# A change to a kernel

A Trainium2 kernel in raw Bass. Each change is traced through the code before it is run; then its result is given, and at the end why.

## The inputs

From the reference program:

~~~python
D_MODEL = 1024
BATCH = 1
SEQ = 256
DEPTH = 1
DEC_BATCH = 1
DEC_SEQ = 1024
PAST_LEN = 512
GRID_W = 64
HEAD_DIM = 128
N_HEADS = D_MODEL // HEAD_DIM
N_KV_HEADS = N_HEADS // 4
Q_BLOCK = 128
ROPE_THETA = 10000.0
ATTN_W = N_HEADS * HEAD_DIM
KV_W = N_KV_HEADS * HEAD_DIM
POOL_WINDOWS = (2, 4, 8, 16)
POOL_GROUPS = len(POOL_WINDOWS)
POOL_W = D_MODEL // 2
POOL_GC = POOL_W // POOL_GROUPS
IN_W = ATTN_W + 2 * KV_W + POOL_W + 2 * D_MODEL
N_EXP_GROUPS = 4
EXP_PER_GROUP = 4
N_EXPERTS = N_EXP_GROUPS * EXP_PER_GROUP
TOP_K = 2
D_EXPERT = 256
EPS = 1e-6
kernel_name = "hybrid_diffusion_prefix_gqa_pool_hiermoe_step"
_drawn_inputs = setup_inputs
def setup_inputs(seed: int = 0) -> dict:
    key = jax.random.key(seed)
    ks = jax.random.split(key, 26)
    f32 = jnp.float32
    nrm = lambda k, shape, s: jax.random.normal(k, shape, f32) * s
    return {
        'x_prompt': nrm(ks[0], (BATCH, SEQ, D_MODEL), 1.0),
        'x_sample': nrm(ks[1], (DEC_BATCH, DEC_SEQ, D_MODEL), 1.0),
        'cache_k': nrm(ks[2], (DEC_BATCH, DEPTH, PAST_LEN, N_KV_HEADS, HEAD_DIM), 1.0),
        'cache_v': nrm(ks[3], (DEC_BATCH, DEPTH, PAST_LEN, N_KV_HEADS, HEAD_DIM), 1.0),
        'c': nrm(ks[4], (DEC_BATCH, D_MODEL), 1.0),
        'c_ctx': nrm(ks[5], (D_MODEL,), 1.0),
        'norm1_g': 1.0 + nrm(ks[6], (DEPTH, D_MODEL), 0.02),
        'norm2_g': 1.0 + nrm(ks[7], (DEPTH, D_MODEL), 0.02),
        'w_ada': nrm(ks[8], (DEPTH, D_MODEL, 6 * D_MODEL), 0.5 * D_MODEL ** -0.5),
        'b_ada': nrm(ks[9], (DEPTH, 6 * D_MODEL), 0.02),
        'w_in': nrm(ks[10], (DEPTH, D_MODEL, IN_W), D_MODEL ** -0.5),
        'q_norm_g': 1.0 + nrm(ks[11], (DEPTH, HEAD_DIM), 0.02),
        'k_norm_g': 1.0 + nrm(ks[12], (DEPTH, HEAD_DIM), 0.02),
        'w_pool': nrm(ks[13], (DEPTH, POOL_GROUPS, POOL_GC, POOL_GC), POOL_GC ** -0.5),
        'pool_scale': 1.0 + nrm(ks[14], (DEPTH, POOL_W), 0.02),
        'w_branch_a': nrm(ks[15], (DEPTH, ATTN_W, D_MODEL), ATTN_W ** -0.5),
        'w_branch_b': nrm(ks[16], (DEPTH, POOL_W, D_MODEL), POOL_W ** -0.5),
        'w_out': nrm(ks[17], (DEPTH, D_MODEL, D_MODEL), D_MODEL ** -0.5),
        'w_router_group': nrm(ks[18], (DEPTH, D_MODEL, N_EXP_GROUPS), D_MODEL ** -0.5),
        'w_router_expert': nrm(ks[19], (DEPTH, D_MODEL, N_EXPERTS), D_MODEL ** -0.5),
        'w_exp_gate': nrm(ks[20], (DEPTH, N_EXPERTS, D_MODEL, D_EXPERT), D_MODEL ** -0.5),
        'w_exp_up': nrm(ks[21], (DEPTH, N_EXPERTS, D_MODEL, D_EXPERT), D_MODEL ** -0.5),
        'w_exp_down': nrm(ks[22], (DEPTH, N_EXPERTS, D_EXPERT, D_MODEL), D_EXPERT ** -0.5),
        'final_norm_g': 1.0 + nrm(ks[23], (D_MODEL,), 0.02),
    }
def setup_inputs(seed=0):
    import zlib
    import numpy as np
    out = dict(_drawn_inputs(seed))
    spreads = {}
    factors = {'cache_k': 8.0,
     'cache_v': 8.0,
     'norm1_g': 2.887,
     'norm2_g': 5.567,
     'q_norm_g': 8.0,
     'k_norm_g': 3.092,
     'pool_scale': 8.0,
     'final_norm_g': 2.902}
    for name, (base, spread) in spreads.items():
        noise = np.random.default_rng([zlib.crc32(name.encode()), seed]).standard_normal(out[name].shape)
        drawn = base * np.exp(spread * noise) if base else spread * noise
        out[name] = __import__('jax').numpy.asarray(drawn.astype(out[name].dtype))
    for name, factor in factors.items():
        out[name] = (out[name] * factor).astype(out[name].dtype)
    return out
~~~

## The kernel

This version passes the check below. Parts that the changes do not touch are left out, as marked.

~~~python
from collections import namedtuple
from contextlib import ExitStack
import numpy as np
import concourse.bass as bass
from concourse import mybir
ALU = mybir.AluOpType
ACT = mybir.ActivationFunctionType
AX = mybir.AxisListType
F32 = mybir.dt.float32
F32R = mybir.dt.float32r
I32 = mybir.dt.int32
P = 128
D = 1024
CTX, LAT, PAST = 256, 1024, 512
TOK = CTX + LAT
TILES = TOK // P
CTX_TILES = CTX // P
KC = D // P
HEADS, KV, HD = 8, 2, 128
# ... lines 20 to 23 left out
EG, EPG, NE, FE = 4, 4, 16, 256
# ... lines 25 to 28 left out
QUAD = 32
# ... lines 30 to 36 left out
HOME, T = 2, 108
FILLS = -(-TOK // T)
HOMES = HOME * NE
WHOLE = float(3 << 22)
SPARE = max(min(k * -(-(TOK - HOME * T) // T), (2 * TOK - (HOME * T - T + 1) * k) // T) for k in range(1, NE + 1))
SLOTS = HOMES + SPARE
# ... lines 43 to 46 left out
    def step(self, ins):
        ins.then_inc(self.sem, 1)
        self.n += 1
        self.eng.wait_ge(self.sem, self.extra + self.n)
# ... lines 51 to 55 left out
def build(nc, io, last_block=99):
    with ExitStack() as ctx:
        base = (nc.sbuf_base + 31) // 32 * 32
        def at(name, shape, dt, off):
            return nc.alloc_sbuf_tensor_at(name, shape, dt, offset=base + off)
# ... lines 61 to 65 left out
        KB = 1024
        RA, RHL, RKV, RW, RS, RC = 0, 40 * KB, 120 * KB, 176 * KB, 200 * KB, 205 * KB
        psum = ctx.enter_context(nc.psum_tensor("psum", [P, 4096], F32))
# ... lines 69 to 73 left out
        ident = small("ident", [P, P])
# ... lines 75 to 86 left out
        rstd = small("rstd", [P, TILES])
        rt = small("rt", [P, TILES])
# ... lines 89 to 127 left out
        sq = [at(f"sq{j}", [P, TOK], F32, RKV + (40 + 5 * j) * KB) for j in range(2)]
# ... lines 129 to 159 left out
        AUX = (3072, 3584)
# ... lines 161 to 173 left out
        with nc.Block() as block:
# ... lines 175 to 457 left out
            def _(act):
# ... lines 459 to 479 left out
                def split(n, j):
                    act.wait_ge(s["w_in0"], 16 * (n + 1))
                    act.wait_ge(s[f"mm{j}"], n)
                    nc.scalar.copy(w_hi[j][:], w_raw[:, :, j * P:(j + 1) * P]).then_inc(s[f"w_hi{j}"], 1)
# ... lines 484 to 528 left out
                def q_sums_out():
# ... lines 530 to 532 left out
                    turned = psum[:, AUX[1]:AUX[1] + 3 * P].rearrange("p (r c h) -> p c r h", c=4, h=QUAD)
                    nc.scalar.copy(q_ss[:, 0:6, :].rearrange("p (c r) h -> p c r h", r=3), turned[:, 0:2, :, 0:HEADS]).then_inc(s["qs_in"], 1)
                    nc.scalar.copy(q_ss[:, 6:10, :].rearrange("p (c r) h -> p c r h", r=2), turned[:, 2:4, 0:2, 0:HEADS]).then_inc(s["qs_in"], 1)
                def root(n, j):
                    act.wait_ge(s["ss_mm"], 2 * n + j + 1)
                    act.wait_ge(s["rs_mm"], j)
                    nc.scalar.activation(rt[:], psum[:, par_sets[j] + TOK:par_sets[j] + TOK + TILES], ACT.Sqrt,
                                         bias=eps[:], scale=1.0 / HD).then_inc(s["rt_sq"], 1)
# ... lines 541 to 570 left out
                def short_exp(z):
                    act.wait_ge(s["s_neg_max"], z + 1)
                    act.wait_ge(s["s_turned"], 2 * z)
                    for g in range(GRP):
                        nc.scalar.activation(sprob[:, g, :], psum[:, AUX[0] + CTX * g:AUX[0] + CTX * (g + 1)], ACT.Exp,
                                             bias=short_nmax[:, g:g + 1], scale=q_tab[:, z % 2, z // 2, 0, g:g + 1], accum_out=short_sum[:, g:g + 1]).then_inc(s["s_exped"], 1)
# ... lines 577 to 616 left out
            def _(pool):
                def split(n, j):
                    pool.wait_ge(s[f"w_hi{j}"], n + 1)
                    nc.gpsimd.tensor_tensor(w_lo[j][:], w_raw[:, :, j * P:(j + 1) * P], w_hi[j][:], ALU.subtract).then_inc(s[f"w_lo{j}"], 1)
# ... lines 621 to 662 left out
            def _(dve):
# ... lines 664 to 832 left out
                with dve.Fori(0, Q_PAIRS) as i:
                    own.enter(i, 12)
                    for j in range(2):
# ... lines 836 to 838 left out
                        dve.sem_inc(s["q_fin"], 1)
                    own.leave(Q_PAIRS)
                for j in range(2):
                    norm_rope(4, j, kraw[j][:], lambda a, b: kraw[j][a:b, CTX:TOK])
                    dve.sem_inc(s["k_fin"], 1)
# ... lines 844 to 853 left out
                def short_norm(z):
                    dve.wait_ge(s["s_exped"], GRP * (z + 1))
                    own.step(nc.vector.reciprocal(short_inv[:], short_sum[:]))
                    nc.vector.tensor_tensor(sprob[:], sprob[:], short_inv[:].unsqueeze(2).broadcast_to([P, GRP, CTX]), ALU.mult).then_inc(s["s_normed"], 1)
# ... lines 858 to 896 left out
        merged = at("merged", [P, KC, TOK], F32, RA)
# ... lines 898 to 903 left out
        x1 = at("x1", [P, TILES, D], F32, RHL)
# ... lines 905 to 911 stand in the diff
        w_scaled = at("w_scaled", [P, 2, KC, QUAD], F32, RS)
# ... lines 913 to 917 left out
        logits = at("logits", [P, TILES, NR], F32, RHL + 43 * KB)
        for n in ("b_hi b_lo a_hi a_lo wo_hi wo_lo at_hi at_lo pl_hi pl_lo rows_ps rows_r rows_st mmB mmA b_out a_out a_in0 a_in1 ga_in merged last "
                  "mh ml mmO o_gated o_x1 sq rt turned x1T parts parts_r logit cst_ps consts wr w_scaled casts h2 h2_st0 h2_st1").split():
            s["m_" + n] = sem("b3_" + n)
        b_in = [sem(f"b3_b_in{q}") for q in range(4)]
        landed = [sem(f"b3_landed{t}") for t in range(TILES)]
        GB_IN, WO_IN = 16, 32
        X_IN = [48] * KC + [16] * (TILES - KC)
        Y_IN = [n + 16 for n in X_IN]
# ... lines 927 to 931 left out
        def row_of(name, q):
            a = 2 * ROW_AT[name]
            return io["rows"][a:a + 2 * KC, :].rearrange("(c q) n -> q c n", q=2)[q:q + 1].broadcast_to([P, KC, P])
# ... lines 935 to 960 left out
        def over_units(eng, prologue, step, epilogue, own=None, per=0, merge_weights=lambda: None):
# ... lines 962 to 1027 left out
        id_sum = routed("id_sum", [P, HOMES])
        trash = routed("trash", [P, HOMES])
        assert r_at[0] <= RC
        k_at = [RHL + 56 * KB]
        def kept(name, shape, dt):
            k_at[0] += (4 * int(np.prod(shape[1:])) + 31) // 32 * 32
            return at(name, shape, dt, k_at[0] - (4 * int(np.prod(shape[1:])) + 31) // 32 * 32)
        ids = kept("ids", [P, SLOTS], I32)
# ... lines 1036 to 1042 stand in the diff
        n_tiles, ends = (kept(n, [P, NE], F32) for n in ("n_tiles", "ends"))
        assert k_at[0] <= RHL + 60 * KB
# ... lines 1045 to 1049 left out
        for n in "g_max e_sum e_dif e_w mask ranks onehot ids_ps weights_ps rows dve_c".split():
# ... lines 1051 to 1058 left out
        xT = [at(f"xT{q}", [P, KC, 4 * T], F32R, (RW + 8 * KB, RHL + 60 * KB)[q]) for q in range(2)]
        yst = [at(f"yst{j}", [P, D], F32, RHL + (40 + 4 * j) * KB) for j in range(2)]
        yst_last = at("yst_last", [P, D], F32, RA + 36 * KB)
        gu_x, gu_s = ([at(f"{n}{c}", [P, 2, 2 * T], F32, RHL + o * KB + 1728 * c) for c in range(2)] for n, o in (("gu_x", 74), ("gu_s", 48)))
        sig, hid = ([at(f"{n}{c}", [P, 2 * T], F32, RHL + o * KB + 896 * c) for c in range(2)] for n, o in (("sig", 52), ("hid", 54)))
        hid_hi = [at(f"hid_hi{q}", [P, 2, 2 * T], F32R, (RS + 2 * KB, RHL + 78 * KB)[q]) for q in range(2)]
        hid_lo = [at(f"hid_lo{q}", [P, 2, 2 * T], F32R, (RW + 22 * KB, RS)[q]) for q in range(2)]
        x_s = at("x_s", [P, KC, T], F32, RW + 8 * KB)
        sig_s, hid_s = (at(n, [P, 2, P], F32, RHL + o * KB) for n, o in (("sig_s", 48), ("hid_s", 49)))
        hidT_s = at("hidT_s", [P, 2, T], F32, RHL + 50 * KB)
        x_row = [kept(f"x_row{j}", [P, 1], I32) for j in range(2)]
        y_row = [kept(f"y_row{j}", [P, 1], I32) for j in range(2)]
        w_gu = io["w_gu"].rearrange("(e p) (c k n) -> e p c k n", p=P, k=KC, n=2 * P)
        w_dn = io["w_dn"].rearrange("(e p) (k n) -> e p k n", p=P, n=D)
        XT_PS, GU_PS, HT_PS, Y_PS = 2048, ((0, 512), (1024, 1536)), 1024, 3072
        def at_start(e, r):
            return isinstance(e, int) and e < 2 and r
        def turned_at(o):
# ... lines 1077 to 1087 stand in the diff
        def over_experts(eng, step, own=None, per=0):
            step(0, 0)
# ... lines 1090 to 1099 left out
        def last_rows(e, r):
            return not more(e, 1) and r == 1
        def later(e, n):
            return not isinstance(e, int) or e >= n
        def more(e, n):
            return not isinstance(e, int) or e + n < NE
# ... lines 1106 to 1109 left out
        def if_spare(eng, body):
            n = eng.value_load(n_spare[0:1, 0:1], min_val=0, max_val=SPARE)
# ... lines 1112 to 1124 stand in the diff
            def _(sp):
                sp.dma_start(io["gates"][2 * GATE_PAIRS], gst_late[0][:]).then_inc(s["c_st"], 16)
# ... lines 1127 to 1129 left out
                sp.wait_ge(s["a_scored"], 3 * GRP)
                for q in range(4):
# ... lines 1132 to 1140 stand in the diff
                for k in range(2, 4):
                    sp.dma_start(pool_raw[k][:], io["poolT"][k]).then_inc(loaded[k], 16)
                def load_gb(c):
                    sp.wait_ge(s["m_at_hi"], c + 1)
                    sp.wait_ge(s["m_at_lo"], c + 1)
                    sp.dma_start(merged[:, c, :], io["gates"][KC + c]).then_inc(landed[c], 16)
# ... lines 1147 to 1159 left out
                def load_wo(k):
                    sp.dma_start(wo_raw[k][:], io["w_out"][k]).then_inc(landed[k], 16)
                def load_x(t):
                    sp.dma_start(x1[:, t, :], io["x"][t]).then_inc(landed[t], 16)
                def load_row(name, dst, q):
                    sp.dma_start(dst[q][:], row_of(name, q)).then_inc(row_in[name, q], 16)
# ... lines 1166 to 1171 stand in the diff
                load_b(4)
# ... lines 1173 to 1213 left out
                for t in range(TILES):
# ... lines 1215 to 1219 left out
                                sp.dma_start(gu_raw[e][:, c], w_gu[e:e + 1, :, c].rearrange("o p k n -> p (o k) n")).then_inc(s[f"e_gu_in{e}{c}"], 16)
# ... lines 1221 to 1226 stand in the diff
                def load_dn(e, q):
                    sp.wait_ge(s["e_down"], 2 * e - 2)
                    sp.dma_start(dn_raw[q][:], w_dn[bass.ds(e, 1)].rearrange("o p k n -> p (o k) n")).then_inc(s[f"e_dn_in{q}"], 16)
                def step(e, q):
                    if more(e, 2):
                        load_gu(e + 2, q, 0)
                        load_gu(e + 2, q, 1)
                    if later(e, 1) and more(e, 1):
                        load_dn(e + 1, 1 - q)
                sp.wait_ge(s["r_rows"], 5)
                for q in range(2):
# ... lines 1238 to 1252 stand in the diff
                def split(x, w=None):
                    if not isinstance(x.u, int) or x.u > 1:
                        pool.wait_ge(s["a_scored"], 12 * x.u - 12)
                    if w:
                        pool.wait_ge(s["a_t_lo1"], uses(w, 1) + 1)
                    q = qT[:, x.kv * GRP:(x.kv + 1) * GRP, bass.ds(x.tok, P)]
                    pass_wait(pool)
                    nc.gpsimd.tensor_copy(q_hi[x.par][:], q).then_inc(s["a_q_hi_r"], 1)
                    pool.wait_ge(s["a_q_hi_r"], x.u)
                    if w:
                        pool.wait_ge(s["a_t_lo1"], uses(w, 2) + 1)
                    pass_wait(pool)
                    nc.gpsimd.tensor_copy(q_row[x.par][:], rows_of_q(x)).then_inc(s["a_q_row"], 1)
                    pass_wait(pool)
                    nc.gpsimd.tensor_tensor(q_lo[x.par][:], q, q_hi[x.par][:], ALU.subtract).then_inc(s["a_q_lo_r"], 1)
                def step(w, x, n, second=False):
                    if n is not None:
                        split(n, w)
# ... lines 1271 to 1275 left out
                for j in range(2):
                    pool.wait_ge(s["r_rows"], j + 1)
                    pass_wait(pool)
                    nc.gpsimd.indirect_dma_start(xg[j][0:T, :], None, io["h2d"], bass.IndirectOffsetOnAxis(x_row[j][0:T, :], 0)).then_inc(s[f"e_xg{j}"], 16)
# ... lines 1280 to 1287 left out
                def add_y(e, r):
                    if not last_rows(e, r):
                        pool.wait_ge(s["e_y"], 2 * e + r + 1)
                    rows, at_row = (yst_last, x_row[1]) if last_rows(e, r) else (yst[r], y_row[r])
                    own.step(nc.gpsimd.tensor_copy(at_row[0:T, :], out_ids[0:T, bass.ds(2 * e + r, 1)]))
                    if last_rows(e, r):
                        pool.wait_ge(s["e_y"], 2 * e + r + 1)
                    pass_wait(pool)
                    nc.gpsimd.indirect_dma_start(io["y_sum"], bass.IndirectOffsetOnAxis(at_row[0:T, :], 0), rows[0:T, :], None,
                                                 bounds_check=TOK - 1, oob_is_err=False, compute_op=ALU.add).then_inc(s["e_xg1" if last_rows(e, r) else f"e_y_st{r}"], 16)
                def step(e, q):
                    if more(e, 2):
                        load_x(e + 2, 0)
                        load_x(e + 2, 1)
                    if later(e, 1):
                        add_y(e - 1, 0)
                        add_y(e - 1, 1)
                pool.wait_ge(s["a_fill"], 16 * TILES)
                pool.wait_ge(s["r_rows"], 4)
# ... lines 1307 to 1316 left out
                def body():
                    pool.wait_ge(s["e_down"], 2 * NE)
                    nc.gpsimd.dma_start(route[:], io["route"]).then_inc(s["o_in"], 16)
                    pool.wait_ge(s["r_rows"], 6)
# ... lines 1321 to 1339 left out
                pool.sem_inc(s["f_all"], 1)
            @block.tensor
            def _(pe):
# ... lines 1343 to 1404 left out
                def step(w, x, n, second=False):
                    for g in range(GRP):
                        block_(w, g)
                        if g < GRP - 1:
                            head(x, g + 1)
                    if n is not None:
                        head(n, 0)
                    tail(w)
# ... lines 1413 to 1576 left out
                def gate_up(e, q, c):
# ... lines 1578 to 1584 left out
                    else:
                        pe.wait_ge(s["r_rows"], 5)
# ... lines 1587 to 1595 left out
                def down(e, q, r):
# ... lines 1597 to 1601 left out
                    if later(e, 1) and o:
                        pe.wait_ge(s["e_y"], 2 * e + r)
                    elif r and o:
                        pe.wait_ge(s["e_y"], 1)
# ... lines 1606 to 1610 left out
                    mm.then_inc(s["e_down"], 1)
                def step(e, q):
                    if later(e, 2) and more(e, 1):
                        turn(e + 1, 0)
                    gate_up(e, q, 0)
                    if not later(e, 2):
                        turn(e + 1, 0)
                    if later(e, 1):
                        down(e - 1, 1 - q, 0)
                    if more(e, 1):
                        turn(e + 1, 1)
                    gate_up(e, q, 1)
                    if later(e, 1):
                        down(e - 1, 1 - q, 1)
# ... lines 1625 to 1631 left out
                def body():
                    pe.wait_ge(s["r_onehot"], 5)
                    pe.wait_ge(s["e_y"], 2 * NE)
# ... lines 1635 to 1640 left out
                    with pe.Fori(0, SPARE) as i:
# ... lines 1642 to 1651 left out
                        for c in range(2):
                            mm = pe.transpose(psum[:, HT_PS + c * T:HT_PS + (c + 1) * T], hid_s[0:T, c, :], ident[0:T, 0:T])
                        mm.then_inc(s["o_hid_turned"], 1)
                        pe.wait_ge(s["o_hidT"], i + 1)
                        for h in range(2):
                            for c in range(2):
                                mm = pe.matmul(psum[0:T, Y_PS + 512 * h:Y_PS + 512 * (h + 1)], hidT_s[:, c, :], dn_raw[0][:, c, 512 * h:512 * (h + 1)],
# ... lines 1659 to 1685 stand in the diff
                    if g == 0 and (not isinstance(x.u, int) or x.u > 1):
# ... lines 1687 to 1690 left out
                    nc.scalar.activation(prob[x.par][:, g, 0:x.keys], psum[:, scores_at(x, g):scores_at(x, g) + x.keys], ACT.Exp, bias=nmax[:, x.par, g:g + 1],
                                         scale=q_row[x.par][:, 0, g:g + 1], accum_out=esum[:, x.par, g:g + 1]).then_inc(s["a_exped"], 1)
# ... lines 1693 to 1703 left out
                def step(w, x, n, second=False):
                    for g in range(GRP):
                        high(w, 3 * g + 1)
                        high(w, 3 * g + 2)
                        if g < GRP - 1:
                            high(w, 3 * g + 3)
                            head(x, g + 1)
                        if second:
                            v_high(1, g)
                    row(w)
                    if n is not None:
                        head(n, 0)
                    high(x, 0)
                def prologue():
                    act.sem_inc(s["a_row"], 1)
# ... lines 1719 to 1760 left out
                for c in range(KC):
                    act.wait_ge(landed[c], WO_IN)
# ... lines 1763 to 1775 left out
                for t in range(TILES):
# ... lines 1777 to 1780 left out
                    nc.scalar.activation(h2[t % 2][:], x1[:, t, :], ACT.Square, accum_out=ssq[:, t:t + 1]).then_inc(s["m_sq"], 1)
                    act.wait_ge(s["m_sq"], t + 1)
                    nc.scalar.activation(rstd[:, t:t + 1], ssq[:, t:t + 1], ACT.Sqrt, bias=eps[:], scale=1.0 / D).then_inc(s["m_rt"], 1)
# ... lines 1784 to 1800 left out
                def x_high(e, q, r):
                    act.wait_ge(s["e_turned"], 2 * e + r + 1)
                    if later(e, 2):
                        act.wait_ge(s["e_gu"], 2 * e - 2)
                    nc.scalar.copy(xT[q][:, :, r * T:(r + 1) * T].rearrange("p (b k) t -> p b k t", b=2),
                                   turned_at(Y_PS if at_start(e, r) else XT_PS)).then_inc(s["e_x_hi"], 1)
# ... lines 1807 to 1812 left out
                def from_low(e, c):
# ... lines 1814 to 1816 left out
                    nc.scalar.copy(gu_x[c][:], products(c)[:, :, 2 * T:4 * T]).then_inc(s["e_gu_x"], 1)
                def sigmoid(e, c):
                    act.wait_ge(s["e_gu_s"], 2 * e + c + 1)
                    if later(e, 1):
                        act.wait_ge(s["e_hid"], 2 * e + c - 1)
                    nc.scalar.activation(sig[c][:], gu_s[c][:, 0, :], ACT.Sigmoid).then_inc(s["e_sig"], 1)
                def hidden_high(e, q, c):
                    act.wait_ge(s["e_hid"], 2 * e + c + 1)
# ... lines 1825 to 1865 stand in the diff
                        nc.scalar.copy(x_s[:].rearrange("p (b k) t -> p b k t", b=2), x_turned).then_inc(s["o_xT"], 1)
                        act.wait_ge(s["o_gu"], i + 1)
                        nc.scalar.activation(sig_s[0:T], gate, ACT.Sigmoid).then_inc(s["o_sig"], 1)
# ... lines 1869 to 1884 stand in the diff
                        nc.scalar.activation(rstd[:, t - 1:t + 1], ssq[:, t - 1:t + 1], ACT.Sqrt, bias=eps[:], scale=1.0 / D).then_inc(s["f_rt"], 1)
            @block.vector
            def _(dve):
# ... lines 1888 to 1899 left out
                def low(x, c):
                    b, g = c % 3, c // 3
                    dve.wait_ge(s[f"a_t_hi{b}"], uses(x, g) + 1)
                    nc.vector.tensor_tensor(pT_lo[b][g % 2][:], psum[:, TP + 512 * b:TP + 512 * b + 512], pT_hi[b][g % 2][:],
                                            ALU.subtract).then_inc(s[f"a_t_lo{b}"], 1)
# ... lines 1905 to 1914 left out
                def v_low(kv, g):
                    v = split_rows(kv, g)
                    dve.wait_ge(s["a_v_hi"], GRP * kv + g + 1)
                    nc.vector.tensor_tensor(v_lo[v], vals[v], v_hi[v], ALU.subtract).then_inc(s["a_v_lo"], 1)
                def step(w, x, n, second=False):
                    for g in range(GRP):
                        low(w, 3 * g + 1)
                        if g < GRP - 1:
                            head(x, g + 1)
                        elif n is not None:
                            head(n, 0)
                        low(w, 3 * g + 2)
                        if g < GRP - 1:
                            low(w, 3 * g + 3)
                        if second:
                            v_low(1, g)
                    inverse_sums(x)
                    out(w)
                    low(x, 0)
# ... lines 1934 to 1942 left out
                def pool_low(k):
                    dve.wait_ge(s["m_pl_hi"], k + 1)
                    nc.vector.tensor_tensor(pool_lo[:, k, :], pool_raw[k][:], pool_hi[:, k, :], ALU.subtract).then_inc(s["m_pl_lo"], 1)
# ... lines 1946 to 1953 left out
                def merge_weights():
                    for q in range(2):
                        dve.wait_ge(s["m_b_hi"], q + 1)
                        nc.vector.tensor_tensor(wb_lo[q][:], wb_raw[q][:], wb_hi[q][:], ALU.subtract).then_inc(s["m_b_lo"], 1)
# ... lines 1958 to 1991 left out
                def gated(c, g, w):
# ... lines 1993 to 2050 left out
                def choose(a, b):
# ... lines 2052 to 2084 left out
                    dve.sem_inc(s["r_e_dif"], 1)
# ... lines 2086 to 2089 left out
                def home_rows(a, b):
# ... lines 2091 to 2102 left out
                    for c in range(2):
# ... lines 2104 to 2106 left out
                        if part or c:
                            dve.sem_inc(s["r_onehot"], 1)
# ... lines 2109 to 2137 left out
                for j in range(2):
                    ts(x_row[j][0:T, :], psum[0:T, IDS + j:IDS + j + 1], -1.0, 0.0, ALU.add, ALU.max).then_inc(s["r_rows"], 1)
                own.step(nc.vector.tensor_copy(id_sum[0:T, :], psum[0:T, IDS:IDS + HOMES]))
                dve.sem_inc(s["r_rows"], 1)
# ... lines 2142 to 2152 left out
                own.step(ts(ids[0:T, 0:HOMES], id_sum[0:T, :], -1.0, 0.0, ALU.add, ALU.max))
                own.step(nc.vector.tensor_copy(ranks[:, EARLY:TILES], rank))
                dve.wait_ge(s["r_ranks"], 3)
                count_ps = psum[:, COUNTS:COUNTS + TILES * NE].rearrange("p (t e) -> p e t", e=NE)
                own.step(nc.vector.reduce_sum(count[:], count_ps, AX.X))
# ... lines 2158 to 2163 stand in the diff
                    own.step(nc.vector.reduce_sum(n_tiles[:], fills[:], AX.X))
                    own.step(tt(sums[:], tabs["upto"].rearrange("p (e f) -> p e f", f=NE), n_tiles[:].unsqueeze(1).broadcast_to([P, NE, NE]), ALU.mult))
                    own.step(nc.vector.reduce_sum(ends[:], sums[:], AX.X))
                    own.step(nc.vector.tensor_copy(n_spare[:], ends[:, NE - 1:NE]))
# ... lines 2168 to 2173 stand in the diff
                    dve.wait_ge(s["e_x_hi"], 2 * e + r + 1)
                    hi, lo = (xT[q][:, :, (r + d) * T:(r + d + 1) * T].rearrange("p (b k) t -> p b k t", b=2) for d in (0, 2))
                    tt(lo, turned_at(Y_PS if at_start(e, r) else XT_PS), hi, ALU.subtract).then_inc(s["e_x_lo"], 1)
                def gu_low(e, q, c):
                    dve.wait_ge(s["e_gu_hi"], 2 * e + c + 1)
                    tt(gu_lo[q][:, c], gu_raw[q][:, c], gu_hi[q][:, c], ALU.subtract).then_inc(s["e_gu_lo"], 1)
                def dn_low(e, q):
                    dve.wait_ge(s["e_dn_hi"], e + 1)
                    tt(dn_lo[q][:], dn_raw[q][:], dn_hi[q][:], ALU.subtract).then_inc(s["e_dn_lo"], 1)
                def hidden(e, c):
# ... lines 2184 to 2186 left out
                    tt(gu_s[c][:], products(c)[:, :, 0:2 * T], gu_x[c][:], ALU.add).then_inc(s["e_gu_s"], 1)
                    dve.wait_ge(s["e_gu_s"], 2 * e + c + 1)
                    tt(gu_s[c][:, 1, :], gu_s[c][:, 1, :], gu_s[c][:, 0, :], ALU.mult).then_inc(s["e_prod"], 1)
                    dve.wait_ge(s["e_sig"], 2 * e + c + 1)
                    dve.wait_ge(s["e_prod"], 2 * e + c + 1)
                    if later(e, 1):
                        dve.wait_ge(s["e_hid_lo"], 2 * e + c - 1)
                    tt(hid[c][:], gu_s[c][:, 1, :], sig[c][:], ALU.mult).then_inc(s["e_hid"], 1)
# ... lines 2195 to 2200 stand in the diff
                    if more(e, 1):
                        gu_low(e + 1, 1 - q, 0)
                    if not later(e, 1):
                        x_low(1, 1, 0)
# ... lines 2205 to 2210 stand in the diff
                        gu_low(e + 1, 1 - q, 1)
                    else:
# ... lines 2213 to 2218 stand in the diff
                x_low(0, 0, 0)
                x_low(0, 0, 1)
# ... lines 2221 to 2226 stand in the diff
                    own.step(tt(starts[:], ends[:], n_tiles[:], ALU.subtract))
                    own.step(ts(starts[:], starts[:], float(HOMES - HOME), None, ALU.add))
# ... lines 2229 to 2253 left out
                    dve.sem_inc(s["r_onehot"], 1)
# ... lines 2255 to 2257 left out
                    own.step(ts(owner[:], owner[:], float(NE - 1), float(P), ALU.min, ALU.mult))
                    own.step(tt(owner[:], owner[:], tabs["row"].broadcast_to([P, SPARE]), ALU.add))
                    own.step(nc.vector.tensor_copy(wrow[:], owner[:]))
                    dve.wait_ge(s["r_ids_ps"], 2)
                    own.step(nc.vector.tensor_copy(id_sum[0:T, 0:SPARE], psum[0:T, IDS_S:IDS_S + SPARE]))
                    own.step(ts(ids[0:T, HOMES:SLOTS], id_sum[0:T, 0:SPARE], -1.0, 0.0, ALU.add, ALU.max))
                    own.step(nc.vector.scalar_tensor_tensor(trash[0:T, 0:SPARE], id_sum[0:T, 0:SPARE], 0.0, tabs["trash"][0:T, HOMES:SLOTS], ALU.is_equal, ALU.mult))
# ... lines 2265 to 2270 stand in the diff
                        dve.wait_ge(s["o_sig"], i + 1)
# ... lines 2272 to 2283 stand in the diff
                def finish(t):
                    r, a, b = rstd[:, t:t + 2], nsq[:, t:t + 2], ntmp[:, t:t + 2]
                    dve.wait_ge(s["f_sq"], t + 2)
                    own.step(ts(a, ssq[:, t:t + 2], 1.0 / D, EPS, ALU.mult, ALU.add))
                    dve.wait_ge(s["f_rt"], t // 2 + 1)
                    own.step(nc.vector.reciprocal(r, r))
                    own.step(nc.vector.scalar_tensor_tensor(b, r, -0.5, a, ALU.mult, ALU.mult))
# ... lines 2291 to 2310 stand in the diff
ROUTE_W = sum(w for _, w in ROUTE_TABLES)
# ... lines 2312 to 2377 left out
    io = {name: nc.dram_tensor("in_" + name, a.shape, f32, kind="ExternalInput").ap() for name, a in arrays.items()}
    for name, shape in (("y", (TOK, D)), ("out_k", (KV, HD, CTX)), ("out_v", (KV, HD, CTX))):
        io[name] = nc.dram_tensor(name, shape, f32, kind="ExternalOutput").ap()
    for name, shape in (("gates", (2 * KC, P, TOK)), ("poolT", (4, P, TOK)), ("rows", (14 * KC, P)), ("csd", (2, D)), ("h2d", (TOK, D)), ("y_sum", (TOK, D))):
        io[name] = nc.dram_tensor(name, shape, f32).ap()
# ... lines 2383 to 2386 left out
~~~

## The check

Each version is built for the chip and then run in the instruction-level simulator with its race detector on. The run must end, and the outputs must be finite and agree with the reference within bounds. A version can fail by a data race, a semaphore race, a deadlock, NaN or inf, wrong values, a read of memory that it has not written, or a refusal by the build. The simulator fills memory that was never written with NaN and refuses most reads of bytes that still belong to an earlier tile.

## Change 1, to the kernel above

~~~diff
--- before.py
+++ after.py
@@ -905,7 +905,9 @@
         gt1_row, m2_row, sh2_row = ([at(f"{n}{q}", [P, KC, P], F32, RHL + (o + 4 * q) * KB) for q in range(2)]
                                     for n, o in (("gt1_row", 40), ("m2_row", 48), ("sh2_row", 56)))
         h2 = [at(f"h2_{j}", [P, D], F32, RHL + (64 + 4 * j) * KB) for j in range(2)]
-        gt2_row = [at(f"gt2_row{q}", [P, KC, P], F32, RA + (16 + 4 * q) * KB) for q in range(2)]
+        gt2_row = [at(f"gt2_row{q}", [P, KC, P], F32, o) for q, o in enumerate((RA + 16 * KB, RHL + 8 * KB))]
+        gt2_lat = at("gt2_lat", [P, D], F32, RHL + 8 * KB)
+        gate_w = [at(f"gate_w{j}", [P, D], F32, RHL + (12 + 4 * j) * KB) for j in range(2)]
         x1T = at("x1T", [P, KC, P], F32, RHL + 72 * KB)
         route = at("route", [P, ROUTE_W], F32, RHL + 76 * KB)
         w_route = at("w_route", [P, KC, NR], F32, RHL + 79 * KB + 256)
@@ -1036,7 +1038,7 @@
         wrow = kept("wrow", [P, SPARE], I32)
         n_spare = kept("n_spare", [P, 1], I32)
         out_ids = kept("out_ids", [P, SLOTS], I32)
-        w_slot = kept("w_slot", [P, SLOTS], F32)
+        w_slot, w_lat, w_ctx = (kept(n, [P, SLOTS], F32) for n in ("w_slot", "w_lat", "w_ctx"))
         w_top = kept("w_top", [P, 2, TILES], F32)
         chosen = kept("chosen", [P, 2, TILES, NE], F32)
         ranks = kept("ranks", [P, TILES, NE], F32)
@@ -1077,11 +1079,11 @@
             return psum[:, o:o + 1024].rearrange("p (b n) -> p b n", n=512)[:, :, 0:4 * T].rearrange("p b (k t) -> p b k t", t=T)
         x_turned = turned_at(XT_PS)
         for n in ("pool_c xg0 xg1 turned x_hi x_lo gu_in00 gu_in01 gu_in10 gu_in11 dn_in0 dn_in1 gu_hi gu_lo dn_hi dn_lo "
-                  "gu gu_x gu_s prod sig hid hid_hi hid_lo down y y_st0 y_st1").split():
+                  "gu gu_x gu_s prod sig hid hid_hi hid_lo down gate_in gate_w y y_st0 y_st1").split():
             s["e_" + n] = sem("b5_" + n)
         for n in "rows final all".split():
             s["f_" + n] = sem("b6_" + n)
-        for n in "pool_c in turned xT gu sig hid_s hid hid_turned hidT down y y_st".split():
+        for n in "pool_c in turned xT gu sig hid_s hid hid_turned hidT gate_w down y y_st".split():
             s["o_" + n] = sem("b5b_" + n)
         def products(c):
             return psum[:, GU_PS[c][0]:GU_PS[c][0] + 1024].rearrange("p (h n) -> p h n", n=512)
@@ -1112,13 +1114,11 @@
             with eng.If(n > 0):
                 body()
         y = [at(f"y_{t}", [P, D], F32, RKV + 4 * t * KB) for t in range(TILES)]
-        BY_PE = (0, 1, 2, 3, 4, 6, 8)
-        BY_DVE = [t for t in range(TILES) if t not in BY_PE]
         def total(t):
-            return psum[:, 1024 * (BY_PE.index(t) % 4):1024 * (BY_PE.index(t) % 4) + D] if t in BY_PE else x1[:, t, :]
+            return x1[:, t, :] if t < CTX_TILES else y[t][:]
         final_g = at("final_g", [P, D], F32, RA + 24 * KB)
         junk = [at(f"junk{j}", [P, D], F32, RA + (28 + 4 * j) * KB) for j in range(2)]
-        for n in "clear gated sum summed sq rt normed st dve_c".split():
+        for n in "gated summed sq rt normed st dve_c".split():
             s["f_" + n] = sem("b6_" + n)
         with nc.Block() as block:
             @block.sync
@@ -1132,9 +1132,9 @@
                     sp.dma_start(wb_raw[q][:], io["w_merge_b"][q]).then_inc(b_in[q], 16)
                 sp.dma_start(pool_raw[1][:], io["poolT"][1]).then_inc(loaded[1], 16)
                 sp.wait_ge(s["a_zero"], 1)
-                for t in range(TILES):
+                for t in range(CTX_TILES):
                     sp.dma_start(io["y_sum"][t * P:(t + 1) * P, :], stage[:, 0:D]).then_inc(s["a_fill"], 16)
-                sp.wait_ge(s["a_fill"], 16 * TILES)
+                sp.wait_ge(s["a_fill"], 16 * CTX_TILES)
                 sp.dma_start(pool_raw[0][:], io["poolT"][0]).then_inc(loaded[0], 16)
                 for b in range(3):
                     sp.wait_ge(s[f"a_turned{b}"], GRP * 15)
@@ -1166,6 +1166,8 @@
                 def store_h2(t):
                     sp.wait_ge(s["m_h2"], t + 1)
                     sp.dma_start(io["h2d"][t * P:(t + 1) * P, :], h2[t % 2][:]).then_inc(s[f"m_h2_st{t % 2}"], 16)
+                    if t >= CTX_TILES:
+                        sp.dma_start(io["y_sum"][t * P:(t + 1) * P, :], x1[:, t, :]).then_inc(s["a_fill"], 16)
                 load_gb(0)
                 load_gb(1)
                 load_gb(2)
@@ -1221,6 +1223,8 @@
                     store_h2(t)
                 for j in range(2):
                     sp.wait_ge(s[f"m_h2_st{j}"], 8 * TILES)
+                sp.wait_ge(s["a_fill"], 16 * TILES)
+                sp.dma_start(gt2_row[1][:], row_of("gt2", 1)).then_inc(s["e_gate_in"], 16)
                 def load_gu(e, q, c):
                     sp.wait_ge(s["e_gu"], 2 * e + c - 3)
                     sp.dma_start(gu_raw[q][:, c], w_gu[bass.ds(e, 1), :, c].rearrange("o p k n -> p (o k) n")).then_inc(s[f"e_gu_in{q}{c}"], 16)
@@ -1238,15 +1242,14 @@
                     sp.dma_start(dn_raw[q][:], w_dn[q:q + 1].rearrange("o p k n -> p (o k) n")).then_inc(s[f"e_dn_in{q}"], 16)
                 over_experts(sp, step)
                 sp.wait_ge(s["e_gu"], 2 * NE)
-                for q in range(2):
-                    sp.dma_start(gt2_row[q][:], row_of("gt2", q)).then_inc(s["f_rows"], 16)
+                sp.dma_start(gt2_row[0][:], row_of("gt2", 0)).then_inc(s["f_rows"], 16)
                 sp.dma_start(final_g[:], io["final_g"].broadcast_to([P, D])).then_inc(s["f_final"], 16)
                 sp.wait_ge(s["f_all"], 1)
                 for t in range(TILES):
                     sp.dma_start(y[t][:], io["y_sum"][t * P:(t + 1) * P, :]).then_inc(landed[t], 16)
                 for t in range(TILES):
                     sp.wait_ge(s["f_normed"], t + 1)
-                    sp.dma_start(io["y"][t * P:(t + 1) * P, :], x1[:, t, :]).then_inc(s["f_st"], 16)
+                    sp.dma_start(io["y"][t * P:(t + 1) * P, :], total(t)).then_inc(s["f_st"], 16)
                 sp.wait_ge(s["f_st"], 16 * TILES)
             @block.gpsimd
             def _(pool):
@@ -1659,27 +1662,6 @@
                                                start=(c == 0), stop=(c == 1))
                         mm.then_inc(s["o_down"], 1)
                 if_spare(pe, body)
-                def residual(t):
-                    n = BY_PE.index(t)
-                    if n >= 4:
-                        pe.wait_ge(s["f_normed"], BY_PE[n - 4] + 1)
-                    for h in (0, 512):
-                        pe.matmul(total(t)[:, h:h + 512], ident[:], x1[:, t, h:h + 512], start=True, stop=False)
-                def join(t):
-                    pe.wait_ge(s["f_gated"], t + 1)
-                    for h in (0, 512):
-                        mm = pe.matmul(total(t)[:, h:h + 512], ident[:], y[t][:, h:h + 512], start=False, stop=True)
-                    mm.then_inc(s["f_sum"], 1)
-                pe.wait_ge(s["e_y"], 2 * NE)
-                pe.wait_ge(s["f_clear"], 1)
-                for n, t in enumerate(BY_PE[0:4]):
-                    if n == 2:
-                        pe.wait_ge(s["f_all"], 1)
-                    residual(t)
-                for n, t in enumerate(BY_PE):
-                    join(t)
-                    if 3 <= n < len(BY_PE) - 1:
-                        residual(BY_PE[n + 1])
             @block.scalar
             def _(act):
                 def head(x, g):
@@ -1825,41 +1807,45 @@
                     if later(e, 2):
                         act.wait_ge(s["e_down"], 2 * e - 2)
                     nc.scalar.copy(hid_hi[q][:, c, :], hid[c][:]).then_inc(s["e_hid_hi"], 1)
-                def y_out(e, r):
-                    act.wait_ge(s["e_down"], 2 * e + r + 1)
-                    if later(e, 1) and not last_rows(e, r):
-                        act.wait_ge(s[f"e_y_st{r}"], 16 * e)
-                    o = Y_PS if more(e, 1) else (Y_PS, 0)[r]
-                    nc.scalar.mul((yst_last if last_rows(e, r) else yst[r])[0:T, :], psum[0:T, o:o + D], w_slot[0:T, bass.ds(2 * e + r, 1)]).then_inc(s["e_y"], 1)
+                def gate_weights(e, r):
+                    if not later(e, 1) and r == 0:
+                        act.wait_ge(s["e_gate_in"], 16)
+                        act.wait_ge(s["r_rows"], 5)
+                    if later(e, 1):
+                        act.wait_ge(s["e_y"], 2 * e + r - 1)
+                    i = bass.ds(2 * e + r, 1)
+                    nc.scalar.activation(gate_w[r][0:T, :], gt2_lat[0:T, :], ACT.Identity, bias=w_ctx[0:T, i], scale=w_lat[0:T, i]).then_inc(s["e_gate_w"], 1)
                 def step(e, q):
                     if later(e, 1) and more(e, 1):
                         x_high(e + 1, 1 - q, 0)
                     if more(e, 1):
                         gu_high(e + 1, 1 - q, 0)
+                    if later(e, 1):
+                        gate_weights(e - 1, 0)
                     from_low(e, 0)
                     if not later(e, 1):
                         x_high(1, 1, 0)
                         x_high(1, 1, 1)
                     sigmoid(e, 0)
                     hidden_high(e, q, 0)
-                    if later(e, 1):
-                        y_out(e - 1, 0)
-                        if more(e, 1):
-                            x_high(e + 1, 1 - q, 1)
+                    if later(e, 1) and more(e, 1):
+                        x_high(e + 1, 1 - q, 1)
                     if more(e, 1):
                         gu_high(e + 1, 1 - q, 1)
                     dn_high(e, q)
+                    if later(e, 1):
+                        gate_weights(e - 1, 1)
                     from_low(e, 1)
                     sigmoid(e, 1)
                     hidden_high(e, q, 1)
-                    if later(e, 1):
-                        y_out(e - 1, 1)
                 x_high(0, 0, 0)
                 x_high(0, 0, 1)
                 over_experts(act, step)
-                y_out(NE - 1, 0)
-                y_out(NE - 1, 1)
+                gate_weights(NE - 1, 0)
+                gate_weights(NE - 1, 1)
                 def body():
+                    act.wait_ge(s["r_rows"], 6)
+                    act.wait_ge(s["e_y"], 2 * NE)
                     with act.Fori(0, SPARE) as i:
                         gate = psum[0:T, 0:2 * FE].rearrange("p (c h n) -> p c h n", c=2, h=2)[:, :, 0, :]
                         act.wait_ge(s["o_turned"], i + 1)
@@ -1869,16 +1855,16 @@
                         act.wait_ge(s["o_hid_turned"], i + 1)
                         nc.scalar.copy(hidT_s[:].rearrange("p c n -> p (c n)"), psum[:, HT_PS:HT_PS + 2 * T]).then_inc(s["o_hidT"], 1)
                         act.wait_ge(s["o_down"], i + 1)
-                        nc.scalar.mul(yst[0][0:T, :], psum[0:T, Y_PS:Y_PS + D], w_slot[0:T, bass.ds(i + HOMES, 1)]).then_inc(s["o_y"], 1)
-                    act.wait_ge(s["o_y"], SPARE)
+                        h = bass.ds(i + HOMES, 1)
+                        nc.scalar.activation(gate_w[0][0:T, :], gt2_lat[0:T, :], ACT.Identity, bias=w_ctx[0:T, h], scale=w_lat[0:T, h]).then_inc(s["o_gate_w"], 1)
+                        act.wait_ge(s["o_y"], i + 1)
                 if_spare(act, body)
-                act.sem_inc(s["f_clear"], 1)
                 nc.scalar.activation(rt[:, 0:1], eps[:], ACT.Sqrt)
                 for t in range(TILES):
-                    if t in BY_PE:
-                        act.wait_ge(s["f_sum"], BY_PE.index(t) + 1)
+                    if t < CTX_TILES:
+                        act.wait_ge(s["f_summed"], t + 1)
                     else:
-                        act.wait_ge(s["f_summed"], BY_DVE.index(t) + 1)
+                        act.wait_ge(landed[t], Y_IN[t])
                     nc.scalar.activation(junk[t % 2][:], total(t), ACT.Square, accum_out=ssq[:, t:t + 1]).then_inc(s["f_sq"], 1)
                     act.wait_ge(s["f_sq"], t + 1)
                     if t % 2:
@@ -2158,6 +2144,9 @@
                 dve.sem_inc(s["r_rows"], 1)
                 own.step(nc.vector.scalar_tensor_tensor(trash[0:T, :], id_sum[0:T, :], 0.0, tabs["trash"][0:T, 0:HOMES], ALU.is_equal, ALU.mult))
                 own.step(nc.vector.scalar_tensor_tensor(out_ids[0:T, 0:HOMES], id_sum[0:T, :], -1.0, trash[0:T, :], ALU.add, ALU.add))
+                def stream_weights(a, b):
+                    own.step(nc.vector.scalar_tensor_tensor(w_lat[0:T, a:b], id_sum[0:T, 0:b - a], float(CTX + 1), w_slot[0:T, a:b], ALU.is_ge, ALU.mult))
+                    own.step(tt(w_ctx[0:T, a:b], w_slot[0:T, a:b], w_lat[0:T, a:b], ALU.subtract))
                 def slot_table():
                     own.step(tt(fills[:], count[:].unsqueeze(2).broadcast_to([P, NE, FILLS]),
                                 tabs["tile0"].unsqueeze(1).broadcast_to([P, NE, FILLS]), ALU.is_gt))
@@ -2168,6 +2157,7 @@
                     dve.wait_ge(s["r_weights_ps"], 1)
                     own.step(nc.vector.tensor_copy(w_slot[0:T, 0:HOMES], psum[0:T, WEIGHTS:WEIGHTS + HOMES]))
                     own.step(tt(w_slot[0:T, 0:HOMES], w_slot[0:T, 0:HOMES], psum[0:T, WEIGHTS + HOMES:WEIGHTS + 2 * HOMES], ALU.add))
+                    stream_weights(0, HOMES)
                     dve.sem_inc(s["r_rows"], 1)
                 tt = nc.vector.tensor_tensor
                 def x_low(e, q, r):
@@ -2195,6 +2185,13 @@
                 def hidden_low(e, q, c):
                     dve.wait_ge(s["e_hid_hi"], 2 * e + c + 1)
                     tt(hid_lo[q][:, c, :], hid[c][:], hid_hi[q][:, c, :], ALU.subtract).then_inc(s["e_hid_lo"], 1)
+                def y_out(e, r):
+                    dve.wait_ge(s["e_gate_w"], 2 * e + r + 1)
+                    dve.wait_ge(s["e_down"], 2 * e + r + 1)
+                    if later(e, 1) and not last_rows(e, r):
+                        dve.wait_ge(s[f"e_y_st{r}"], 16 * e)
+                    o = Y_PS if more(e, 1) else (Y_PS, 0)[r]
+                    tt((yst_last if last_rows(e, r) else yst[r])[0:T, :], psum[0:T, o:o + D], gate_w[r][0:T, :], ALU.mult).then_inc(s["e_y"], 1)
                 def step(e, q):
                     if later(e, 1) and more(e, 1):
                         x_low(e + 1, 1 - q, 0)
@@ -2205,6 +2202,8 @@
                         x_low(1, 1, 1)
                     hidden(e, 0)
                     hidden_low(e, q, 0)
+                    if later(e, 1):
+                        y_out(e - 1, 0)
                     if later(e, 1) and more(e, 1):
                         x_low(e + 1, 1 - q, 1)
                     if more(e, 1):
@@ -2213,6 +2212,8 @@
                         dn_low(e, q)
                     hidden(e, 1)
                     hidden_low(e, q, 1)
+                    if later(e, 1):
+                        y_out(e - 1, 1)
                     if more(e, 1):
                         dn_low(e, q)
                 gu_low(0, 0, 0)
@@ -2221,6 +2222,8 @@
                 slot_table()
                 gu_low(0, 0, 1)
                 over_experts(dve, step)
+                y_out(NE - 1, 0)
+                y_out(NE - 1, 1)
                 def body():
                     dve.wait_ge(s["e_down"], 2 * NE)
                     dve.wait_ge(s["o_in"], 16)
@@ -2265,6 +2268,7 @@
                     own.step(nc.vector.scalar_tensor_tensor(out_ids[0:T, HOMES:SLOTS], id_sum[0:T, 0:SPARE], -1.0, trash[0:T, 0:SPARE], ALU.add, ALU.add))
                     own.step(nc.vector.tensor_copy(w_slot[0:T, HOMES:SLOTS], psum[0:T, WEIGHTS:WEIGHTS + SPARE]))
                     own.step(tt(w_slot[0:T, HOMES:SLOTS], w_slot[0:T, HOMES:SLOTS], psum[0:T, WEIGHTS + SPARE:WEIGHTS + 2 * SPARE], ALU.add))
+                    stream_weights(HOMES, SLOTS)
                     dve.sem_inc(s["r_rows"], 1)
                     with dve.Fori(0, SPARE) as i:
                         gate, up = (psum[0:T, 0:2 * FE].rearrange("p (c h n) -> p c h n", c=2, h=2)[:, :, h, :] for h in range(2))
@@ -2272,12 +2276,15 @@
                         nc.vector.tensor_tensor(sig_s[0:T], sig_s[0:T], gate, ALU.mult).then_inc(s["o_hid_s"], 1)
                         dve.wait_ge(s["o_hid_s"], i + 1)
                         nc.vector.tensor_tensor(hid_s[0:T], sig_s[0:T], up, ALU.mult).then_inc(s["o_hid"], 1)
+                        dve.wait_ge(s["o_down"], i + 1)
+                        dve.wait_ge(s["o_gate_w"], i + 1)
+                        nc.vector.tensor_tensor(yst[0][0:T, :], psum[0:T, Y_PS:Y_PS + D], gate_w[0][0:T, :], ALU.mult).then_inc(s["o_y"], 1)
                 if_spare(dve, body)
                 own = Tally(dve, s["f_dve_c"])
                 tt, ts = nc.vector.tensor_tensor, nc.vector.tensor_scalar
                 def gate(t):
                     dve.wait_ge(landed[t], Y_IN[t])
-                    tt(y[t][:], y[t][:], gt2_row[int(t >= CTX_TILES)][:].rearrange("p k n -> p (k n)"), ALU.mult).then_inc(s["f_gated"], 1)
+                    tt(y[t][:], y[t][:], gt2_row[0][:].rearrange("p k n -> p (k n)"), ALU.mult).then_inc(s["f_gated"], 1)
                 def join(t):
                     dve.wait_ge(s["f_gated"], t + 1)
                     tt(x1[:, t, :], x1[:, t, :], y[t][:], ALU.add).then_inc(s["f_summed"], 1)
@@ -2291,20 +2298,15 @@
                     own.step(tt(b, b, r, ALU.mult))
                     own.step(nc.vector.scalar_tensor_tensor(r, b, 1.5, r, ALU.add, ALU.mult))
                     for u in (t, t + 1):
-                        nc.vector.scalar_tensor_tensor(x1[:, u, :], total(u), rstd[:, u:u + 1], final_g[:], ALU.mult, ALU.mult).then_inc(s["f_normed"], 1)
-                dve.wait_ge(s["f_rows"], 32)
+                        nc.vector.scalar_tensor_tensor(total(u), total(u), rstd[:, u:u + 1], final_g[:], ALU.mult, ALU.mult).then_inc(s["f_normed"], 1)
+                dve.wait_ge(s["f_rows"], 16)
+                for t in range(CTX_TILES):
+                    gate(t)
+                for t in range(CTX_TILES):
+                    join(t)
+                dve.wait_ge(s["f_final"], 16)
                 for t in range(0, TILES, 2):
-                    gate(t)
-                    gate(t + 1)
-                    for u in (t, t + 1):
-                        if u in BY_DVE:
-                            join(u)
-                    if t == 4:
-                        dve.wait_ge(s["f_final"], 16)
-                    if t >= 4:
-                        finish(t - 4)
-                finish(TILES - 4)
-                finish(TILES - 2)
+                    finish(t)
         return {}
 ROUTE_TABLES = [("desc", EG), ("before", P), ("tile0", FILLS), ("upto", NE * NE), ("home", NE), ("slot", SLOTS), ("token", TILES),
                 ("col", P), ("row", 1), ("trash", SLOTS)]
~~~

### Trace

1. Hunks in order.
 - gt2_row[1] moves to RHL+8 KB. gt2_lat uses the same bytes, and gate_w0/1 go at RHL+12 and RHL+16 KB.
 - w_lat and w_ctx are added to the kept area.
 - e_gate_in, e_gate_w and o_gate_w are new semaphores; f_clear and f_sum go.
 - total(t) becomes x1 for t<2 and y[t] otherwise.
 - SP: zero fill for 2 tiles only; x1 goes into y_sum for t≥2; the gt2 latent row loads early, the context row late; output is stored from total(t).
 - PE: residual/join removed.
 - ACT: y_out replaced by gate_weights; new spare body; final waits.
 - DVE: stream_weights, y_out, spare multiply, new finish order.

2. Kept space, limit 4096 bytes. ids 224, wrow 96 (SPARE: k=2 gives min(20,21)=20, k=3 gives min(30,20)=20; SLOTS=52), n_spare 32, out_ids 224, w_slot+w_lat+w_ctx 672, w_top 96, chosen 1280, ranks 640, n_tiles and ends 128. The sum is 3392, below the assert at RHL+60 KB. x_row and y_row add 128, giving 3520. Any other kept names in lines left out are unseen, with 576 bytes over.

3. Overlap with x1. x1[:, t] is at RHL+4t KB, so gt2_lat covers tile 2 and gate_w covers tiles 3 and 4. Does anything read those tiles later? total(t) uses x1 only for t<2, and the removed residual was the other late reader. The early readers are Square, h2, the transposes and the new y_sum DMA. SP waits `m_h2_st` 80 on each parity and `s["a_fill"], 16 * TILES` before the gt2 load. Square feeds rstd and so h2. The DMA reads are closed by a_fill = 32 + 8*16 = 160. The PE transposes stand in left-out lines; PE is in order, and tile 9's h2 needs tile 9's projection, which would follow the transposes of tiles 2 to 4 if tiles are interleaved. x1 stayed live through the experts before, so no expert buffer lay there.

4. a_fill counts. First wait: only two DMAs issued, 32 = 16*CTX_TILES, exact. The next eight come in store_h2, and both SP and pool wait for 160, the full count. Does pool scatter before the x1 fill? `pool.wait_ge(s["a_fill"], 16 * TILES)` precedes its steps. x1[:, t] is final when h2 of t is done, by `m_h2`, t+1. Any other wait on a_fill in left-out lines is unseen.

5. Is the gt2 row in DRAM by then? The store of rows and its wait are in left-out lines; m2_row and sh2_row come from the same table on the same queue earlier. Nothing printed shows a late store of gt2.

6. gt2_lat is read under another name than gt2_row[1]. Row [P, KC, P] flattens to [P, 1024] in the same order, so the bytes are the loaded ones. ACT waits e_gate_in 16, a complete DMA count. Fixed-offset tensors overlap by design here, so address tracking finds written bytes. Whether the allocator objects to aliases by name is not shown.

7. Weights. id_sum is token+1, so latent tokens (id ≥256) give ≥257 = CTX+1. w_lat = w_slot there and w_ctx = 0; context has w_lat = 0 and w_ctx = w. Empty slots have 0 in both. Every instruction is in own.step, which waits. The `sem_inc` to r_rows 5 follows. tt is bound later in the function but before slot_table is called; own is rebound only after the spare body. id_sum is read later than before: could its bytes be reused? The hidden writers in RS (hid_hi0, hid_lo1) come after `hidden`, which DVE issues after slot_table. The base of the routed area is left out; id_sum is next to last in it. For an overlap with xT0 it would have to lie below RW+21.5 KB, that is 197.5 KB. Spare: columns 32:52 pair with id_sum 0:20, which has just been written; r_rows 6 follows.

8. ACT operands. Identity with [108,1] scale and bias in SBUF is legal: the Trainium skill's ScalarE page gives func(scale*in+bias) with per-partition pointers. DVE y_out has one PSUM and one SBUF tensor, within the rule of at most one PSUM tensor input, both starting at partition 0; output is SBUF.

9. Counts of gate_w. gate_weights(E,r) for E≥1 waits e_y ≥ 2E+r-1. y_out(E-1,r) is increment number 2(E-1)+r+1 = 2E+r-1, exactly the last reader of gate_w[r]. E=1: 1 and 2. E=7: 13 and 14. E=15: 29 and 30. y_out(E,r) waits e_gate_w 2E+r+1, the matching one. E=0 waits the row and r_rows 5 once, with r=1 behind it on the in-order ACT queue.

10. Deadlock, middle step e=7. ACT gate_weights(6,0) needs e_y 11 = y_out(5,0), in DVE step 6 after hidden_low(6,0); of ACT, that needs only step 6. gate_weights(6,1) needs e_y 12 = y_out(5,1), the DVE end of step 6, needing ACT's hidden_high(6,1) and PE down(5,1) of step 6. Both earlier.
 DVE y_out(6,0) needs e_gate_w 13, issued by ACT before from_low(7,0), and e_down 13, PE after gate_up(7,0). PE down(6,0) needs e_y 12, earlier, and dn_low(6), at DVE's end of step 6. PE then does turn(8,1); x_low(8,0) already precedes y_out(6,0). PE down(6,1) needs e_y 13 = y_out(6,0), and y_out(6,1) follows hidden(7,1), which gate_up(7,1) feeds before down(6,1). No cycle closes.

11. yst reuse. y_out(6,r) waits e_y_st 96, the six scatters 0 to 5; add_y(5,r) is in pool step 6. For 15: r=0 waits 240 = 15 scatters; r=1 uses yst_last with no wait, guarded by e_down 32 as the old ACT write was. First trip E=0 waits none. Closed.

12. PSUM. Y_PS is banks 6 and 7; PE writes again only after e_y, now from DVE after its read. down(15,1) goes to banks 0 and 1 while y_out(15,0) reads 6 and 7. The spare PE body waits e_y 32, and ACT's body too, so gate_w0 and PSUM are free.

13. Spare trip. ACT writes gate_w0 and waits o_y i+1; DVE waits o_down and o_gate_w i+1, multiplies, increments o_y. The next Y_PS write needs o_hidT i+2, issued by ACT after o_y i+1, so DVE's read is ordered. yst[0] reuse: the old ACT write also waited only o_down, so protection came through the pool's next gather and PE; those pool lines are left out, but DVE waits the same o_down. First trip: trash and tables as before. No cycle: DVE enters its body after its y_outs, and ACT's wait for r_rows 6 comes from DVE code needing only pool and PE.

14. End. f_rows 16 is one DMA. gate/join for t=0,1: f_gated 1 and 2; DVE waits f_gated 1 before join 0. ACT Square waits f_summed 1, 2, then landed[t] at Y_IN (64 for t=2..7, 32 for 8 and 9): X_IN + 16. finish(0) waits f_sq 2, f_rt 1; finish(8) waits f_sq 10, f_rt 5. y[t] for t≥2 reaches DVE through ACT's landed wait and f_sq. In-place normalise follows ACT's read; SP stores after f_normed t+1. Values: y_sum already holds x1 + gated sum, so no second join is right; context still adds gt2*y.

15. Removed waits: f_clear guarded the PE's PSUM reuse, gone with it. y loads in RKV still wait f_all.

16. Semaphores: three added, two removed, net one more; the total cannot be formed from the printed lines.

17. Forecast: a pass. The riskiest new access is the gt2 load over x1 tile 2 with gate_w over tiles 3 and 4; `sp.wait_ge(s["a_fill"], 16 * TILES)` together with the h2 store waits closes it. The remaining doubts rest on left-out lines: PE reads of x1, the routed base and the semaphore total. A data race would be the next likeliest.

Verdict before the run: it passes the check (chance of passing: 77 in 100).

### Result

The version read memory that it had not written, or went out of bounds.

~~~text
RuntimeError: Attempt to read data for sbuf tensor gt2_lat_3587 (id: 160) accessed memory that's potentially conflicting with
  - gt2_row1_3586 (line 60, 
~~~

## Trying a fix

The message refuses a read of `gt2_lat_3587` (id 160) because its bytes may conflict with `gt2_row1_3586`; the list is cut after line 60, which is the address of the tensor's creation in `at`. The change places `gt2_row[1]` and `gt2_lat` both at `RHL + 8 * KB`, each 4096 bytes per partition. SP loads the row into `gt2_row[1]`, and nothing writes `gt2_lat`. ACT then reads `gt2_lat[0:T, :]` in `gate_weights`, and the spare body would do the same. The waits order the load, but the bytes belong to the tensor that was written. A repair has to make writer and reader one tensor. Making `gt2_lat` a flattened view of `gt2_row[1]` mends both reads in one line and leaves the DMA's shape alone. The other new tensors, `gate_w`, `w_lat` and `w_ctx`, are written and read under their own names.

~~~diff
--- before.py
+++ after.py
@@ -907,5 +907,5 @@
         h2 = [at(f"h2_{j}", [P, D], F32, RHL + (64 + 4 * j) * KB) for j in range(2)]
         gt2_row = [at(f"gt2_row{q}", [P, KC, P], F32, o) for q, o in enumerate((RA + 16 * KB, RHL + 8 * KB))]
-        gt2_lat = at("gt2_lat", [P, D], F32, RHL + 8 * KB)
+        gt2_lat = gt2_row[1][:].rearrange("p k n -> p (k n)")
         gate_w = [at(f"gate_w{j}", [P, D], F32, RHL + (12 + 4 * j) * KB) for j in range(2)]
         x1T = at("x1T", [P, KC, P], F32, RHL + 72 * KB)
~~~

The DMA writes `gt2_row1`, and both ACT reads now name that tensor, with KC * P = 1024 elements in the same order. The removed `gate` used the same rearrange, and slicing a rearranged view is done elsewhere. No offset, count or wait changes. The remaining risk is a fault behind this one: a race of the gt2 load or `gate_w` with left-out PE reads of `x1`, or a reuse of `id_sum`. A pass is likelier. Chance of passing: 80 in 100.

The patched version passed the check.

The run confirms that one tensor for writer and reader ends the refusal, and that nothing behind it fails the check; the patched version was not run on a chip. Addresses, values and waits stay the same, so the patch only quiets the check. It gives up nothing but the separate tensor. The forecast's "The removed `gate`" is wrong: `gate` stays, with `gt2_row[0]`. The printed lines show no other such pair.

## Why change 1 failed

The deciding rule is ownership: the simulator refuses most reads of bytes that still belong to another tensor's write, whatever the order. It comes from the check's text and from the message. Before the change `gate` read `gt2_row` under the name that the DMA had written, so no read crossed names.

On a chip the same 1024 floats per partition would be read after the full DMA count of 16; by the code only the checker objects to this pair. Not run on a chip.

The trace in hindsight. Step 6 went wrong. It found the exact place, "gt2_lat is read under another name than gt2_row[1]", then closed it with "the bytes are the loaded ones" and "address tracking finds written bytes". Its one doubt about aliases was put to the allocator, not to the simulator's reads. That assumed that the checker follows addresses alone, although the check's text says that it refuses most reads of bytes still belonging to an earlier tile. The test could be made on the printed lines: find a write to `gt2_lat`.

Step 3 treated the overlap as a question of ordering against `x1` and did not apply the ownership rule to the pair. Step 17 named the load over `x1` tile 2 as the riskiest access and left the alias out of its doubts.

Step 16's count holds: the diff adds `gate_in` and `gate_w` under `e_` and `gate_w` under `o_`, three in all, and removes `clear` and `sum` under `f_`, so the net is one more. The pass of the patched version bears out the steps' doubts on left-out lines as harmless to the check.

To carry over. When a change reads bytes through one fixed-offset tensor, look for the last write of those bytes and the name that it goes through. If that is another tensor's name, the simulator refuses most such reads, however well they are ordered. Writer and reader then have to name one tensor, for instance through a view of the written one.
